# A change to a kernel

A Trainium2 kernel in Tile for eight cores. Each change is traced through the code before it is run; then its result is given, and at the end why.

## The inputs

From the reference program:

~~~python
D_MODEL = 1024
BATCH = 1
SEQ = 512
DEPTH = 2
HEAD_DIM = 64
HEADS_PER_GROUP = 4
GROUP_WIDTH = HEADS_PER_GROUP * HEAD_DIM
N_MIXERS = 4
D_MIX = N_MIXERS * GROUP_WIDTH
MLA_Q_RANK = 192
MLA_KV_RANK = 128
MLA_NOPE_DIM = HEAD_DIM
MLA_ROPE_DIM = 32
MLA_V_DIM = HEAD_DIM
ROPE_THETA = 10000.0
Q_BLOCK = 128
MOBA_BLOCK = 256
MOBA_TOPK = 3
MOBA_Q_CHUNK = 32
CONV_WIDTH = 31
NUM_BUCKETS = 32
MAX_DISTANCE = 1024
NORM_EPS = 1e-6
COLS_MLA = MLA_Q_RANK + MLA_KV_RANK + MLA_ROPE_DIM
COLS_SB = 3 * GROUP_WIDTH
COLS_MOBA = 3 * GROUP_WIDTH
COLS_CONV = 2 * GROUP_WIDTH
COLS_GATE = D_MIX
D_IN_PROJ = COLS_MLA + COLS_SB + COLS_MOBA + COLS_CONV + COLS_GATE
SPLITS = [COLS_MLA, COLS_MLA + COLS_SB, COLS_MLA + COLS_SB + COLS_MOBA,
          COLS_MLA + COLS_SB + COLS_MOBA + COLS_CONV]
kernel_name = "hymba_mla_stickbreak_moba_conformer"
_drawn_inputs = setup_float32
def setup_float32(seed: int = 0) -> dict:
    key = jax.random.key(0)
    ks = jax.random.split(key, 16)
    f32 = jnp.float32
    def nrm(k, shape, fan_in):
        return jax.random.normal(k, shape, f32) * (fan_in ** -0.5)
    def gain(k, shape):
        return 1.0 + 0.05 * jax.random.normal(k, shape, f32)
    return {
        "x": jax.random.normal(ks[0], (BATCH, SEQ, D_MODEL), f32),
        "pre_norm_g": gain(ks[1], (DEPTH, D_MODEL)),
        "w_in": nrm(ks[2], (DEPTH, D_MODEL, D_IN_PROJ), D_MODEL),
        "mla_q_norm_g": gain(ks[3], (DEPTH, MLA_Q_RANK)),
        "mla_w_uq": nrm(ks[4], (DEPTH, MLA_Q_RANK, HEADS_PER_GROUP * (MLA_NOPE_DIM + MLA_ROPE_DIM)), MLA_Q_RANK),
        "mla_kv_norm_g": gain(ks[5], (DEPTH, MLA_KV_RANK)),
        "mla_w_ukv": nrm(ks[6], (DEPTH, MLA_KV_RANK, HEADS_PER_GROUP * (MLA_NOPE_DIM + MLA_V_DIM)), MLA_KV_RANK),
        "rel_bias": 0.2 * jax.random.normal(ks[7], (NUM_BUCKETS, HEADS_PER_GROUP), f32),
        "conv_dw_w": nrm(ks[8], (DEPTH, CONV_WIDTH, GROUP_WIDTH), CONV_WIDTH),
        "conv_dw_b": 0.02 * jax.random.normal(ks[9], (DEPTH, GROUP_WIDTH), f32),
        "conv_ln_g": gain(ks[10], (DEPTH, GROUP_WIDTH)),
        "conv_ln_b": 0.02 * jax.random.normal(ks[11], (DEPTH, GROUP_WIDTH), f32),
        "conv_pw_w": nrm(ks[12], (DEPTH, GROUP_WIDTH, GROUP_WIDTH), GROUP_WIDTH),
        "conv_pw_b": 0.02 * jax.random.normal(ks[13], (DEPTH, GROUP_WIDTH), f32),
        "w_out": nrm(ks[14], (DEPTH, D_MIX, D_MODEL), D_MIX),
        "post_norm_g": gain(ks[15], (DEPTH, D_MODEL)),
    }
def setup_float32(seed=0):
    import zlib
    import numpy as np
    out = dict(_drawn_inputs(seed))
    spreads = {}
    factors = {'mla_q_norm_g': 6.989,
     'mla_kv_norm_g': 3.938,
     'conv_ln_b': 3.807,
     'conv_dw_b': 2.779,
     'conv_pw_b': 3.793}
    for name, (base, spread) in spreads.items():
        noise = np.random.default_rng([zlib.crc32(name.encode()), seed]).standard_normal(out[name].shape)
        drawn = base * np.exp(spread * noise) if base else spread * noise
        out[name] = __import__('jax').numpy.asarray(drawn.astype(out[name].dtype))
    for name, factor in factors.items():
        out[name] = (out[name] * factor).astype(out[name].dtype)
    return out
def setup_inputs():
    return {k: jnp.asarray(v).astype(jnp.bfloat16) for k, v in setup_float32(0).items()}
~~~

## The kernel

This version passes the check below. Parts that the changes do not touch are left out, as marked.

~~~python
import contextlib
import math
import types
import numpy as np
import concourse.bass as bass
from concourse import mybir
from concourse.replica_groups import get_cc_xor_peer_info, get_hbm_peer
BF = mybir.dt.bfloat16
F32 = mybir.dt.float32
F32R = mybir.dt.float32r
ACT = mybir.ActivationFunctionType
OP = mybir.AluOpType
AX = mybir.AxisListType
GROUPS = [list(range(8))]
EPS = 1e-6
NEG = -30000.0
ORDERS = ((
    "K1 K kT xk CV cem ce Q qT xg xx V vsm xv cast lq kmr UQ VM KN vml qm km r12 qmr SM nmb Pb zcm XS x4 "
    "zc TAP cvs Db G CT csrc tc MS nma Pa sp CUM gem ge MT aT PTbA PTbD bst crs sg cn PVO PVS ST oas2 "
    "oas1 to Da AT cv2 PTaA PTaD csem cse GC gecm PVM gec sT obs tm W PW sgc OP1 yc ym OP2 OP3 "
), (
    "K1 K kT xk CV cem ce Q qT xg xx V vsm xv lq kmr UQ VM KN vml qm km r12 qmr SM nmb Pb zcm XS x4 zc "
# ... lines 23 to 25 left out
BUCKET_STARTS = [1, 2, 3, 4, 5, 6, 7, 8, 9, 10, 11, 12, 13, 14, 15, 16,
                 21, 27, 35, 46, 59, 77, 99, 128, 166, 216, 280, 363, 470]
def input_shard_spec():
    return {"x": (None, ("core_a", "core_b", "hbm"), None)}
def bf16_array(a):
    import ml_dtypes
    return np.asarray(a, np.float32).astype(ml_dtypes.bfloat16)
# ... lines 33 to 81 left out
def kernel(tc, ins, outs):
# ... lines 83 to 88 left out
    bvec = nc.dram_tensor("bias_vec", [4096], BF)
# ... lines 90 to 94 left out
    with tc.sbuf_pool(name="sb", bufs=1) as sb, \
            tc.psum_pool(name="ps", bufs=1) as pp, contextlib.ExitStack() as stack:
        def st(name, shape, dt=BF):
            return sb.tile(shape, dt, name=name)
        def tmp(name, shape, dt=BF):
            return sb.tile(shape, dt, name=name, tag=name)
        def bank(b, dt=F32):
            return pp.tile([128, 512 if dt == F32 else 1024], dt, name=f"bank{b}", tag=f"b{b}")
        def order(inst, after, sync=True):
            cls = mybir.DependencyClass.Sync if sync else mybir.DependencyClass.NoSync
            tc.add_manual_dep(inst.ins, after.ins.name,
                              mybir.DependencyInfo(cls, mybir.DependencyReason.DATA), reason="order")
        def load(out, in_, after=None, eng=None):
            d = (eng or nc.sync).dma_start(out=out, in_=in_)
            if after is not None:
                order(d, after)
            return d
        class InOrder:
            def __init__(self, eng):
                self.eng, self.last = eng, None
            def follow(self, inst):
                if self.last is not None:
                    order(inst, self.last, sync=False)
                self.last = inst
                return inst
            def __getattr__(self, name):
                call = getattr(self.eng, name)
                return lambda *a, **k: self.follow(call(*a, **k))
# ... lines 123 to 131 left out
        cb = st("cb", [128, 1280])
        anti = cb[:, 0:128]
        neg_tri, neg_one = cb[:, 128:256], cb[:, 256:384]
        sb_mask = cb[:, 384:640].rearrange("p (k q) -> p k q", k=2)
        ml_mask = cb[:, 640:896]
        far_to_own, own_to_far = cb[:, 896:1024], cb[:, 1024:1152]
        picks = cb[:, 1152:1280].rearrange("p (o t c) -> p o t c", o=2, t=2)
        cf = st("cf", [128, 320], F32)
        junkw = st("junkw", [128, 512])
        x4 = st("x4", [128, 544])
        epst = st("epst", [128, 1], F32)
        pool.memset(junkw[:], 0.0)
        pair = st("pair", [128, 128], F32)
        vec.tensor_copy(pair[:], pair_b)
        def warm(n):
            w = bank(7)
            for _ in range(n):
                pe.matmul(w[:], junkw[:, 0:128], junkw[:], start=True, stop=True)
        warm(6)
        gpre = st("gpre", [128, 2, 512])
        gpost = st("gpost", [128, 2, 512])
        def load_gain(t, src, l, after=None):
            for half in range(2):
                a = src[l:l + 1, 512 * half:512 * half + 512]
                load(out=t[64 * half:64 * half + 64, l], in_=bass.AP(
                    tensor=a.tensor, offset=a.offset, ap=[[0, 64], [1, 512]]), after=after,
                     eng=nc.sync if after or not half else nc.scalar)
        load_gain(gpre, ins["pre_norm_g"], 0)
        nc.scalar.preload_act_table_set("natural_log_exp_and_others")
        def load_gains(after):
            for half in range(2):
                a = ins["post_norm_g"][:, 512 * half:512 * half + 512]
                load(out=gpost[64 * half:64 * half + 64], in_=bass.AP(
                    tensor=a.tensor, offset=a.offset, ap=[[0, 64], [1024, 2], [1, 512]]), after=after)
            load_gain(gpre, ins["pre_norm_g"], 1, after)
        dwraw = st("dwraw", [32, 2, 32])
        oh = sb.tile([33, 1024], BF, name="oh", tag="yn")
        relb = st("relb", [33, 4])
        vec.memset(relb[32:33, :], NEG)
        wms = [st(f"wm{l}", [128, 8, 384]) for l in range(2)]
        wqkvs = [st(f"wqkv{l}", [128, 8, 3, 2, 64]) for l in range(2)]
        wcs = [st(f"wc{l}", [128, 8, 2, 64]) for l in range(2)]
        wghs = [st(f"wgh{l}", [128, 8, 3, 64]) for l in range(2)]
        wgcs = [st(f"wgc{l}", [128, 8, 256]) for l in range(2)]
        wos = [st(f"wo{l}", [128, 8, 1024]) for l in range(2)]
        def wi(l):
            return w_in[l].rearrange("(c p) n -> p c n", p=128)
        def load_wm(l, after=None):
            wm = wms[l]
            load(out=wm[:, :, 0:352], in_=wi(l)[:, :, 0:352], after=after)
        def swap_wm(l):
            wm = wms[l]
            pool.tensor_copy(wm[:, :, 352:368], wm[:, :, 336:352])
            pool.tensor_copy(wm[:, :, 368:384], wm[:, :, 320:336])
        def load_qkv(l, i, after=None):
            for m in range(2):
                d = load(out=wqkvs[l][:, :, i, m, :],
                         in_=wi(l)[:, :, bass.ds(352 + 768 * m + 256 * i + sh * 64, 64)], after=after)
            return d
        def load_wc(l, after=None):
            for i in range(2):
                d = load(out=wcs[l][:, :, i, :], in_=wi(l)[:, :, bass.ds(1888 + 256 * i + sh * 64, 64)],
                         after=after)
            return d
        def load_wg(l, after=None):
            for m in range(3):
                load(out=wghs[l][:, :, m], in_=wi(l)[:, :, bass.ds(2400 + 256 * m + sh * 64, 64)], after=after)
        def load_wgc(l, after=None):
            load(out=wgcs[l][:], in_=wi(l)[:, :, 3168:3424], after=after)
        def load_wo(l, after, parts=range(4)):
            for n in parts:
                if n < 2:
                    load(out=wos[l][64 * n:64 * n + 64, 0:4, :],
                         in_=w_out[l][256 * n + 256:256 * n + 512].rearrange("(h d) n -> d h n", d=64),
                         after=after)
                else:
                    c, row = ((6, 768), (4, 0))[n - 2]
                    load(out=wos[l][:, c:c + 2, :],
                         in_=w_out[l][row:row + 256].rearrange("(c p) n -> p c n", p=128), after=after)
        load_wm(0)
        load_qkv(0, 1)
        glat = st("glat", [128, 2, 3])
        load(out=cf[:], in_=cf_dram[bass.ds(spid, 1)].rearrange("o p n -> (o p) n"))
        pool.memset(x4[:, 0:32], 0.0)
        pool.memset(epst[:], EPS)
        load(out=relb[0:32, :], in_=ins["rel_bias"][:, :], eng=nc.gpsimd)
        load(out=oh[:], in_=oh_dram[:, :], eng=nc.gpsimd)
        load(out=glat[:, :, 0], in_=ins["mla_q_norm_g"][:, 0:128].rearrange("o p -> p o"), eng=nc.gpsimd)
        load(out=glat[0:64, :, 1], in_=ins["mla_q_norm_g"][:, 128:192].rearrange("o p -> p o"), eng=nc.gpsimd)
        load(out=glat[:, :, 2], in_=ins["mla_kv_norm_g"][:, :].rearrange("o p -> p o"), eng=nc.gpsimd)
        load(out=dwraw[0:31], in_=ins["conv_dw_w"][:, :, bass.ds(ppid * 32, 32)].rearrange("l t c -> t l c"),
             eng=nc.gpsimd)
        load(out=dwraw[31:32], eng=nc.gpsimd,
             in_=ins["conv_dw_b"][:, bass.ds(ppid * 32, 32)].rearrange("(o l) c -> o l c", o=1))
        uqa = st("uqa", [128, 2, 96])
        uqb = st("uqb", [64, 2, 96])
        uq = ins["mla_w_uq"]
        ukv = st("ukv", [128, 2, 128])
        bv = sb.tile([4, 1024], BF, name="bv", tag="ge")
        hank = st("hank", [128, 2, 2, 128])
        lnp = st("lnp", [128, 2, 2, 2])
        lnpf = st("lnpf", [128, 2, 2, 2], F32)
        wpw = st("wpw", [128, 2, 2, 256])
        pwb = st("pwb", [128, 2, 2])
        def bias_table():
            for i in range(2):
                ps = bank(5 + i)
                pe.matmul(ps[0:4, :], relb[:], oh[:, 512 * i:512 * i + 512], start=True, stop=True)
                act.copy(bv[:, 512 * i:512 * i + 512], ps[0:4, :])
            act.dma_start(out=bvec[:].rearrange("(h n) -> h n", h=4), in_=bv[:])
        def load_hank(after):
            for half in range(2):
                for pb in range(4):
                    a = bvec[bass.ds(sh * 1024 + 64 * pb + (64 - 64 * shf if half else 32), 1)]
                    load(out=hank[32 * pb:32 * pb + 32, half].rearrange("p j (r a) -> p (j r) a", a=32),
                         in_=bass.AP(tensor=a.tensor, offset=a.offset, ap=[[1, 32], [64, 8], [1, 32]]),
                         after=after)
        def load_mla(after):
            load(out=uqa[:], in_=uq[:, 0:128, bass.ds(sh * 96, 96)].rearrange("l r n -> r l n"), after=after)
            load(out=uqb[:], in_=uq[:, 128:192, bass.ds(sh * 96, 96)].rearrange("l r n -> r l n"), after=after)
            load(out=ukv[:], in_=ins["mla_w_ukv"][:, :, bass.ds(sh * 128, 128)].rearrange("l r n -> r l n"),
                 after=after)
        def load_small(after):
            small = [(lnp[:, n], src.rearrange("l (c p) -> p l c", p=128))
                     for n, src in enumerate((ins["conv_ln_g"], ins["conv_ln_b"]))]
            small.append((pwb[:], ins["conv_pw_b"].rearrange("l (c p) -> p l c", p=128)))
            small.append((wpw[:].rearrange("p l c n -> p (l c) n"),
                          ins["conv_pw_w"].rearrange("l (c p) n -> p (l c) n", p=128)))
            for out, in_ in small:
                load(out=out, in_=in_, after=after)
        ident_r = st("ident_r", [128, 128], F32R)
        vec.tensor_copy(ident_r[:], ident)
        ones = st("ones", [128, 128])
        vec.memset(ones[:], 1.0)
        ones15 = st("ones15", [128, 128])
        vec.memset(ones15[:], 1.5)
        wuqa = st("wuqa", [128, 2, 128], F32R)
        wuqb = st("wuqb", [64, 2, 128], F32R)
        wukv = st("wukv", [128, 2, 128], F32R)
        def cast_mla():
            for dst, src in ((wuqa, uqa), (wuqb, uqb)):
                pool.tensor_copy(dst[:, :, 0:96], src[:])
                pool.tensor_copy(dst[:, :, 96:112], src[:, :, 80:96])
                pool.tensor_copy(dst[:, :, 112:128], src[:, :, 64:80])
            pool.tensor_copy(wukv[:], ukv[:])
        dwts = [st(f"dwt{l}", [128, 9], F32) for l in range(2)]
        wdw = [st(f"wdw{l}", [128, 8, 32]) for l in range(2)]
        def taps_table():
            ps = bank(3)
            for l in range(2):
                for r in range(4):
                    pe.matmul(ps[32 * r:32 * r + 32, 9 * l:9 * l + 9], dwraw[:, l, :],
                              ip[0:32, 256 + 9 * r:265 + 9 * r], start=True, stop=True,
                              tile_position=(0, 32 * r))
            for l in range(2):
                vec.tensor_copy(dwts[l][:], ps[:, 9 * l:9 * l + 9])
            for l in range(2):
                pool.tensor_tensor(wdw[l][:], ip[:, 292:324].unsqueeze(1).to_broadcast([128, 8, 32]),
                                   dwts[l][:, 0:8].unsqueeze(2).to_broadcast([128, 8, 32]), OP.mult)
        def rsqrt(out, in_):
            act.activation(out, in_, ACT.Ln, bias=epst[0:out.shape[0], :])
            act.activation(out, out, ACT.Exp, scale=-0.5)
        def rstd_pair(name, ss):
            ps = bank(3)
            pe.matmul(ps[:, 0:1], pair[:], ss, start=True, stop=True)
            r = tmp(name, [128, 1], F32)
            rsqrt(r[:], ps[:, 0:1])
            return r
        def sum_squares(name, src):
            junk = tmp("sqjunk", [128, 512])
            ss = tmp(name, [128, 1], F32)
            act.activation(junk[:], src, ACT.Square, accum_out=ss[:])
            return ss
        hgs_all = [[st(f"hg{l}{i}", [128, 4, 8, 32]) for i in range(2)] for l in range(2)]
        lgs = [st(f"lg{l}", [128, 3, 8, 64], F32R) for l in range(2)]
        cgs = [st(f"cg{l}", [64, 8, 32]) for l in range(2)]
        obgs = [st(f"obg{l}", [64, 8, 32]) for l in range(2)]
        oags = [st(f"oag{l}", [128, 8, 32]) for l in range(2)]
        ktps = [st(f"ktp{l}", [128, 256]) for l in range(2)]
        xgps = [st(f"xgp{l}", [128, 128]) for l in range(2)]
        vsps = [st(f"vsp{l}", [128, 2, 2, 64]) for l in range(2)]
        xalls = [st(f"xall{i}", [128, 8, 256]) for i in range(2)]
        every = hgs_all[0] + hgs_all[1] + lgs + cgs + obgs + oags + ktps + xgps + vsps + xalls
        evt = st("evt", [1, 24])
        cc = stack.enter_context(
            tc.collective(replica_groups=GROUPS, shared_outs=[t[:] for t in every], sems=20))
        slots = list(cc.sems)
        def broadcast(dst, src, pattern, how):
            recv = slots.pop(0)
            with tc.high_priority():
                inc = cc.remote_dma_broadcast_einops(dst, src, remote_sem=recv, **{how: pattern})
                pool.follow(cc.last_trigger)
                cc.wait_inc(recv, inc, acquire=[dst])
                e = pool.memset(evt[0:1, len(slots):len(slots) + 1], 0.0)
            return e
        def exchange(dst, src):
            recv = slots.pop(0)
            for arm in tc.SwitchCoreId([mybir.EngineType.Pool], n=128):
                peer = get_hbm_peer(arm.pa)
                cc.remote_dma(dst, src, remote_sem=recv, pid=peer.peer_pid,
                              routing_id=peer.peer_routing_id, dma_engine_mask=peer.peer_dma_mask)
            cc.wait_inc(recv, 16, acquire=[dst])
        stats = [st(f"stat{q}", [128, 4], F32) for q in range(2)]
        vec.memset(stats[1][:], 0.0)
        wrow = [4 * (k % 2) + k // 2 for k in range(8)]
        def mm(*a, **k):
            k["skip_group_check"] = True
            return pe.matmul(*a, **k)
        def sig_min(e, v):
            vec.tensor_scalar(e, v, -40.0, None, OP.max)
        def sig_act(e):
            act.activation(e, e, ACT.Exp, scale=-1.0)
            act.activation(e, e, ACT.Ln, bias=1.0)
            act.activation(e, e, ACT.Exp, scale=-1.0)
        def times(out, a, b):
            vec.tensor_tensor(out, a, b, OP.mult)
        xcur = xb[:]
        for l in range(2):
            wm, wqkv, wc, wgh, wgc, wo = wms[l], wqkvs[l], wcs[l], wghs[l], wgcs[l], wos[l]
            if l == 0:
                junk = tmp("yg", [128, 512], F32)
                act.activation(junk[:], xcur, ACT.Square, accum_out=stats[0][:, 3:4])
                rstd = rstd_pair("prs", stats[0][:, 3:4])
                bias_table()
                warm(1)
            h = tmp("h", [128, 512], F32R)
            tps = (bank(2), bank(4))
            hgs = hgs_all[l]
            hts = []
            htl = tmp("htl", [128, 8, 64])
            halves = [slice(256 * i, 256 * i + 256) for i in range(2)]
            for cols in halves:
                vec.scalar_tensor_tensor(h[:, cols], xcur[:, cols], rstd[:], gpre[:, l, cols],
                                               OP.mult, OP.mult)
            for i, cols in enumerate(halves):
                for j in (2 * i, 2 * i + 1):
                    mm(tps[i][:, 128 * (j % 2):128 * (j % 2) + 128], h[:, 128 * j:128 * j + 128], ident_r[:],
                       start=True, stop=True)
                ht8 = st(f"ht{l}{i}", [128, 4, 4, 64])
                ht = ht8[:, :, 0, :]
                (act.copy if i else vec.tensor_copy)(
                    ht, tps[i][:, 0:256].rearrange("p (c r) -> p c r", c=4))
                vec.tensor_copy(ht8[:, :, 1:4, :], ht.unsqueeze(2).to_broadcast([128, 4, 3, 64]))
                e_h = broadcast(hgs[i][:], ht8[:].rearrange("p c h (f a) -> p c (h f) a", f=2),
                                "R p c S a -> S p c R a", how="rearrange")
                hts.append(ht)
            for i in range(2):
                vec.tensor_tensor(
                    htl[:, 4 * i:4 * i + 4], tps[i][:, 0:256].rearrange("p (c r) -> p c r", c=4),
                    hts[i], OP.subtract)
            def own(k):
                return hts[k // 4][:, k % 4, :]
            def full(k):
                return hgs[k // 4], k % 4
            if l == 0:
                swap_wm(0)
                warm(2)
            sg, sgc = tmp("sg", [128, 384]), tmp("sgc", [128, 128])
            gec = tmp("gec", [128, 128], F32)
            def gate_mm(b):
                gcp = bank(b)
                for o in range(2):
                    for k in range(8):
                        mm(gcp[:, 64 * o:64 * o + 64], wgc[:, wrow[k], 128 * o:128 * o + 128], own(k),
                           start=k == 0, stop=k == 7)
                return gcp
            lat = bank(6)
            latv = lat[:, 0:192].rearrange("p (s r) -> p s r", s=3)
            pieces = ((0, 0, 0, 128), (2, 0, 192, 320), (1, 0, 128, 192), (1, 64, 320, 384))
            for n in range(2):
                for s, p0, c0, c1 in pieces:
                    p1 = p0 + c1 - c0
                    for k in range(8):
                        mm(latv[p0:p1, s, :], wm[:, wrow[k], c0:c1], htl[:, k, :] if n else own(k),
                           start=n == 0 and s == 0 and k == 0, stop=k == 7 and n == 1,
                           tile_position=(0, p0))
            lsq = tmp("lsq", [128, 3, 64])
            act.activation(lsq[:], latv, ACT.Square)
            warm(1)
            lst = bank(4)
            mm(lst[:, 0:64], ones[:], lsq[:, 0, :], start=True, stop=False)
            mm(lst[:, 0:64], ones[0:64, :], lsq[0:64, 1, :], start=False, stop=True)
            mm(lst[:, 64:128], ones15[:], lsq[:, 2, :], start=True, stop=True)
            if l == 0:
                taps_table()
                load_wc(0, after=e_h)
                load_qkv(0, 0, after=e_h)
                load_mla(e_h)
                load_qkv(0, 2, after=e_h)
            lrs = tmp("lrs", [128, 2, 64], F32)
            lts = st(f"lts{l}", [128, 3, 64], F32R)
            pool.memset(lts[96:128, 1, :].bitcast(F32), 0.0)
            k1 = tmp("k1", [96, 64], F32)
            k2 = tmp("k2", [96, 64], F32)
            vec.tensor_tensor(k1[64:96, :], latv[64:96, 1, :], cf[64:96, 0:64], OP.mult)
            vec.tensor_tensor(k2[64:96, :], latv[96:128, 1, :], cf[96:128, 0:64], OP.mult)
            vec.tensor_tensor(lts[64:96, 1, :], k1[64:96, :], k2[64:96, :], OP.add)
            act.activation(lrs[:].rearrange("p s r -> p (s r)"), lst[:, 0:128], ACT.Ln,
                                 bias=epst[:], scale=1.0 / 192)
            act.activation(lrs[:], lrs[:], ACT.Exp, scale=-0.5)
            for s, n, r in ((0, 128, 0), (1, 64, 0), (2, 128, 1)):
                vec.scalar_tensor_tensor(lts[0:n, s, :], latv[0:n, s, :], glat[0:n, l, s:s + 1],
                                               lrs[0:n, r, :], OP.mult, OP.mult)
            lg = lgs[l]
            e_l = broadcast(lg[:], lts[:], "R p s a -> S p s R a", how="repeat")
            if l == 0:
                load(out=cb[:], in_=cb_src[:, :], after=e_l)
                load_hank(e_l)
                load_wg(0, e_l)
                load_small(e_l)
                load_wgc(0, after=e_l)
                load_gains(e_l)
                load_wo(0, e_l, (0,))
            else:
                load_wg(1, e_l)
                load_qkv(1, 2, after=e_l)
                load_wgc(1, after=e_l)
                load_wo(1, e_l, (0,))
            lgq = tmp("lgq", [128, 2, 8, 32], F32R)
            class Softmax:
                def __init__(self, tag):
                    self.tag = tag
                def maxes(self):
                    self.nm = tmp(f"nm{self.tag}", [128, 2], F32)
                    for t, s in enumerate(self.s):
                        vec.tensor_reduce(self.nm[:, t:t + 1], s, AX.X, OP.max, negate=True)
                def exps(self):
                    self.rs = tmp(f"rs{self.tag}", [128, 2], F32)
                    self.P = tmp(f"P{self.tag}", [128, 768])
                    for t, (s, lo, n) in enumerate(zip(self.s, (0, 256), (256, 512))):
                        act.activation(self.P[:, lo:lo + n], s, ACT.Exp,
                                       bias=self.nm[:, t:t + 1], accum_out=self.rs[:, t:t + 1])
                def norm(self):
                    vec.reciprocal(self.rs[:], self.rs[:])
                    self.D = tmp(f"D{self.tag}", [128, 2, 128])
                    vec.tensor_tensor(self.D[:], ident.unsqueeze(1).to_broadcast([128, 2, 128]),
                                      self.rs[:].unsqueeze(2).to_broadcast([128, 2, 128]), OP.mult)
                def transposes(self, banks):
                    P, D = self.P, self.D
                    self.pa, self.pb = bank(banks[0]), bank(banks[1])
                    for kb in range(2):
                        mm(self.pa[:, 256 * kb:256 * kb + 128], P[:, 128 * kb:128 * kb + 128], D[:, 0, :],
                           start=True, stop=True)
                        mm(self.pa[:, 256 * kb + 128:256 * kb + 256], P[:, 256 + 128 * kb:384 + 128 * kb],
                           D[:, 1, :], start=True, stop=True)
                    for kb in range(2, 4):
                        mm(self.pb[:, 128 * (kb - 2):128 * (kb - 1)], P[:, 256 + 128 * kb:384 + 128 * kb],
                           D[:, 1, :], start=True, stop=True)
                    self.PT = tmp(f"PT{self.tag}", [128, 768])
                def copy_a(self):
                    act.copy(self.PT[:, 0:512], self.pa[:])
                def copy_b(self):
                    vec.tensor_copy(self.PT[:, 512:768], self.pb[:, 0:256])
            def pv(b, v, PT):
                o = bank(b)
                for kb in range(4):
                    for t in range(2):
                        if kb < 2:
                            src = PT[:, 256 * kb + 128 * t:256 * kb + 128 * t + 128]
                        elif t:
                            src = PT[:, 256 + 128 * kb:384 + 128 * kb]
                        else:
                            continue
                        mm(o[64 * t:64 * t + 64, 0:128], v(kb), src, start=kb == 0,
                           stop=kb == (3 if t else 1), tile_position=(0, 64 * t))
                return o
            def gated(dst, o, m):
                for t in range(2):
                    times(dst[:, 4 * t:4 * t + 4].rearrange("p s a -> p (s a)"), o[64 * t:64 * t + 64, 0:128],
                          sg[64 * t:64 * t + 64, 128 * m:128 * m + 128])
            v = types.SimpleNamespace()
            moba, mla = Softmax("b"), Softmax("a")
            kT, qT = st(f"kT{l}", [128, 256]), tmp("qT", [128, 256])
            ce, xg = tmp("ce", [128, 128], F32), st(f"xg{l}", [128, 128])
            ktp, xgp, vsp = ktps[l], xgps[l], vsps[l]
            zns = (512, 256)
            zcs = [tmp(f"zc{i}", [128, n], F32) for i, n in enumerate(zns)]
            sps = [tmp(f"sp{i}", [128, n]) for i, n in enumerate(zns)]
            km, qm = tmp("km", [96, 512], F32R), tmp("qm", [96, 256], F32R)
            r1, r2 = tmp("r1", [96, 256], F32), tmp("r2", [96, 256], F32)
            vml, vsm = tmp("vml", [128, 4, 64]), st(f"vsm{l}", [128, 2, 2, 64])
            cvs, aT = tmp("cvs", [128, 128]), tmp("aT", [128, 768])
            ge = tmp("gate", [128, 384], F32)
            bst, bag, crs = tmp("bst", [64, 6], F32), tmp("bag", [64, 2], F32), tmp("crs", [64, 1], F32)
            cn = tmp("cn", [64, 256])
# ... lines 517 to 525 left out
            def zreg(kb, t):
                if kb < 2:
                    return v.z[0][:, 256 * kb + 128 * t:256 * kb + 128 * t + 128]
                return v.z[1][:, 128 * (kb - 2):128 * (kb - 2) + 128]
            def spreg(kb, t):
                if kb < 2:
                    return sps[0][:, 256 * kb + 128 * t:256 * kb + 128 * t + 128]
                return sps[1][:, 128 * (kb - 2):128 * (kb - 2) + 128]
            class Step:
                def K1():
                    v.kps = bank(2)
                    keys(range(4))
                def K():
                    keys(range(4, 8))
                def kT():
                    act.copy(kT[:], v.kps[:, 0:256])
                def xk():
                    exchange(ktp[:], kT[:])
                def xx():
                    exchange(xgp[:], xg[:])
                def xv():
                    exchange(vsp[:], vsm[:])
                def lq():
                    pool.tensor_copy(lgq[:], lg[:, 0:2, :, bass.ds(phf * 32, 32)])
                def Q():
                    v.qps = getattr(v, "qps", None) or bank(3)
                    for k in range(8):
                        hg, kk = full(k)
                        mm(v.qps[:, 0:256], wqkv[:, wrow[k], 0].rearrange("p m d -> p (m d)"),
                           hg[:, kk], start=k == 0, stop=k == 7)
                def qT():
                    act.mul(qT[:], v.qps[:, 0:256], 0.125)
                def CV():
                    v.cp = bank(4)
                    for i in (1, 0):
                        for k in range(8):
                            hg, kk = full(k)
                            for t in range(2):
                                mm(v.cp[64 * t:64 * t + 64, 128 * i:128 * i + 128], wc[:, wrow[k], i, :],
                                   hg[:, kk, 4 * t:4 * t + 4, :], start=k == 0, stop=k == 7,
                                   tile_position=(0, 64 * t))
                def cem():
                    sig_min(ce[:], v.cp[:, 128:256])
                def ce():
                    sig_act(ce[:])
                def xg():
                    times(xg[:], v.cp[:, 0:128], ce[:])
                def SM():
                    v.z = (bank(0), bank(1))
                    moba.s = (bank(5)[:, 0:256], bank(6)[:])
                    def keyt(kb, p0):
                        return (ktp if kb % 2 else kT)[p0:p0 + 64, 128 * (kb // 2):128 * (kb // 2) + 128]
                    def sb(kb):
                        out, t0 = (v.z[0][:, 256 * kb:256 * kb + 256], 0) if kb < 2 else (zreg(kb, 1), 128)
                        mm(out, keyt(kb, 0), qT[0:64, t0:256], start=kb in (0, 2), stop=False,
                           tile_position=(0, 0))
                    def mo(kb):
                        for t in range(kb // 2, 2):
                            mm(moba.s[t][:, 128 * kb:128 * kb + 128], qT[64:128, 128 * t:128 * t + 128],
                               keyt(kb, 64), start=kb == 0, stop=False, tile_position=(64, 0))
# ... lines 586 to 590 left out
                    for t in (1, 0):
                        mm(moba.s[t], anti, hank[:, :, 1 - t:2, :].rearrange("p h j x -> p j h x"),
                           start=False, stop=True)
                def zcm():
                    for zc, z, n in zip(zcs, v.z, zns):
                        vec.tensor_scalar(zc[:], z[:, 0:n], 30.0, None, OP.min)
                def zc():
                    for zc in zcs:
                        act.activation(zc[:], zc[:], ACT.Exp)
                        act.activation(zc[:], zc[:], ACT.Ln, bias=1.0)
                def sp():
                    for sp, zc, z, n in zip(sps, zcs, v.z, zns):
                        vec.tensor_tensor(sp[:], z[:, 0:n], zc[:], OP.max)
                nmb, Pb, Db = moba.maxes, moba.exps, moba.norm
                def UQ():
                    v.ups = getattr(v, "ups", None) or bank(3)
                    mm(v.ups[:, 0:256], wuqa[:, l, :], lgq[:, 0], start=True, stop=False)
                    mm(v.ups[:, 0:256], wuqb[:, l, :], lgq[0:64, 1], start=False,
                       stop=True)
                def KN():
                    v.knp = bank(2)
                    mm(v.knp[:], wukv[:, l, :], lg[:, 2], start=True, stop=True)
                def VM():
                    v.ups = getattr(v, "ups", None) or bank(3)
                    for t in range(4):
                        mm(v.ups[:, 256 + 64 * t:320 + 64 * t],
                           lg[:, 2, 2 * t:2 * t + 2, :].rearrange("p r a -> p (r a)"),
                           wukv[:, l, 64:128], start=True, stop=True)
                def kmr():
                    pool.tensor_copy(km[64:96, :].rearrange("p (r a) -> p r a", r=8), lg[64:96, 1])
                def km():
                    act.copy(km[0:64, :], v.knp[0:64, :])
                def qm():
                    act.mul(qm[0:64, :], v.ups[0:64, 0:256], 96 ** -0.5)
                def r12():
                    vec.tensor_tensor(r1[64:96, :], v.ups[64:96, 0:256], cf[64:96, 64:320], OP.mult)
                    vec.tensor_tensor(r2[64:96, :], v.ups[96:128, 0:256], cf[96:128, 64:320], OP.mult)
                def qmr():
                    vec.tensor_tensor(qm[64:96, :], r1[64:96, :], r2[64:96, :], OP.add)
                def vml():
                    vec.tensor_copy(vml[:], v.ups[:, 256:512].rearrange("p (t d) -> p t d", t=4))
                def XS():
                    v.xs = bank(4)
                    mm(v.xs[:, 0:4], junkw[:, 0:128], junkw[:, 0:4], start=True, stop=False)
                    for data, far in ((xg, 0), (xgp, 1)):
                        for off in range(2):
# ... lines 637 to 649 left out
                def x4():
                    vec.tensor_copy(x4[:, 32:544], v.xs[:])
                def TAP():
                    v.cv = bank(4)
                    for g in range(8):
                        for j in range(4):
                            c0 = 32 + 128 * j - 4 * g
                            mm(v.cv[32 * j:32 * j + 32, 0:128], wdw[l][:, g, :], x4[:, c0:c0 + 128],
                               start=g == 0, stop=g == 7, tile_position=(0, 32 * j))
                def cvs():
                    act.activation(cvs[:], v.cv[:, 0:128], ACT.Identity, bias=dwts[l][:, 8:9])
                def CT():
                    v.ctp = bank(4, BF)
                    for i in range(2):
                        pe.transpose(v.ctp[0:64, 128 * i:128 * i + 128], cvs[:, 64 * i:64 * i + 64], ident)
                def csrc():
                    vec.tensor_copy(
                        csrc[:].rearrange("p (j i) c -> p i j c", i=2),
                        v.ctp[0:64, 0:256].rearrange("p (i j c) -> p i j c", i=2, j=4))
                def cast():
                    cast_mla()
                def tc():
                    e = broadcast(cg[:], csrc[:], "R p S a -> S p R a", how="rearrange")
                    if l == 0:
                        load_wo(0, e, (1, 2, 3))
                    else:
                        load_wo(1, e, (1, 2, 3))
                def V():
                    v.qps = getattr(v, "qps", None) or bank(3)
                    for t in range(2):
                        for k in range(8):
                            hg, kk = full(k)
                            mm(v.qps[:, 256 + 128 * t:384 + 128 * t],
                               hg[:, kk, 4 * t:4 * t + 4, :].rearrange("p r a -> p (r a)"),
                               wqkv[:, wrow[k], 2].rearrange("p m d -> p (m d)"), start=k == 0, stop=k == 7)
                def vsm():
                    vec.tensor_copy(vsm[:].rearrange("p t m d -> p (t m d)"), v.qps[:, 256:512])
                def MS():
                    mla.s = (bank(3)[:, 0:256], bank(2)[:])
                    for t, s in enumerate(mla.s):
                        mm(s, qm[:, 128 * t:128 * t + 128], km[:, 0:256 + 256 * t], start=True, stop=False)
                        mm(s[:, 256 * t:256 * t + 256], ident, ml_mask, start=False, stop=True)
                nma, Pa, Da = mla.maxes, mla.exps, mla.norm
                def CUM():
                    za, zb = v.z
                    mm(za[:, 0:256], neg_tri, sps[0][:, 0:256], start=False, stop=False)
                    mm(za[:, 0:256], far_to_own, sps[0][:, 256:512], start=False, stop=False)
                    mm(za[:, 256:512], neg_tri, sps[0][:, 256:512], start=False, stop=False)
                    mm(za[:, 256:512], own_to_far, sps[0][:, 0:256], start=False, stop=False)
                    for kb in range(2):
                        for k2 in (2, 3):
                            mm(zreg(kb, 1), neg_one, spreg(k2, 1), start=False, stop=k2 == 3)
                    mm(zb[:, 0:256], neg_tri, sps[1][:], start=False, stop=False)
                    mm(zb[:, 0:128], far_to_own, sps[1][:, 128:256], start=False, stop=True)
                    mm(zb[:, 128:256], own_to_far, sps[1][:, 0:128], start=False, stop=True)
                def aT():
                    act.activation(aT[:, 0:512], v.z[0][:], ACT.Exp)
                    act.activation(aT[:, 512:768], v.z[1][:, 0:256], ACT.Exp)
                def MT():
                    moba.transposes((6, 5))
                PTbA, PTbD = moba.copy_a, moba.copy_b
                def AT():
                    mla.transposes((2, 3))
                PTaA, PTaD = mla.copy_a, mla.copy_b
                def G():
                    v.gp = bank(7)
                    for m in (1, 2, 0):
                        for k in range(8):
                            for t in range(2):
                                mm(v.gp[64 * t:64 * t + 64, 128 * m:128 * m + 128], wgh[:, wrow[k], m],
                                   full(k)[0][:, full(k)[1], 4 * t:4 * t + 4, :], start=k == 0, stop=k == 7,
                                   tile_position=(0, 64 * t))
                def gem():
                    sig_min(ge[:], v.gp[:, 0:384])
                def ge():
                    sig_act(ge[:])
                def sg():
                    times(sg[:], v.gp[:, 0:384], ge[:])
                def PVS():
                    v.osb = pv(0, lambda kb: values(kb, 0), aT)
                def PVO():
                    v.omo = pv(6, lambda kb: values(kb, 1), moba.PT)
                def PVM():
                    v.oml = pv(1, lambda kb: vml[:, kb, :], mla.PT)
                def oas1():
                    gated(oas[0:64], v.osb, 1)
                def oas2():
                    gated(oas[64:128], v.omo, 2)
                def to():
                    broadcast(oag[:], oas[:], "R p S a -> S p R a", how="rearrange")
                def obs():
                    gated(obs[:], v.oml, 0)
                def tm():
                    e = broadcast(obg[:], obs[:], "R p S a -> S p R a", how="rearrange")
                    if l == 0:
                        load_wm(1, after=e)
                        load_qkv(1, 1, after=e)
                        load_qkv(1, 0, after=e)
                        load_wc(1, after=e)
                        swap_wm(1)
                def bst():
                    vec.bn_stats(bst[:], cgf)
                    vec.bn_aggr(bag[:], bst[:])
                def crs():
                    rsqrt(crs[:], bag[:, 1:2])
                def cn():
                    vec.tensor_scalar(cn[:], cgf, bag[:, 0:1], crs[:], OP.subtract, OP.mult)
                    if l == 0:
                        vec.tensor_copy(lnpf[:], lnp[:])
                def ST():
                    v.stp = bank(4, BF)
                    for c in range(2):
                        pe.transpose(v.stp[:, 64 * c:64 * c + 64], cn[:, 128 * c:128 * c + 128],
                                     ident[0:64, 0:64])
                def cv2():
                    for c in range(2):
                        vec.tensor_scalar(cv2[:, c, :], v.stp[:, 64 * c:64 * c + 64], lnpf[:, 0, l, c:c + 1],
                                          lnpf[:, 1, l, c:c + 1], OP.mult, OP.add)
                def csem():
                    sig_min(cse[:], cv2f)
                def cse():
                    sig_act(cse[:])
                def sT():
                    pool.tensor_tensor(sT[:].rearrange("p c r -> p (c r)"), cv2f, cse[:], OP.mult)
                def GC():
                    v.gcp = gate_mm(6)
                def gecm():
                    sig_min(gec[:], v.gcp[:, 0:128])
                def gec():
                    sig_act(gec[:])
                def sgc():
                    times(sgc[:], v.gcp[:, 0:128], gec[:])
                def PW():
                    v.pw = bank(4)
                    for o in range(2):
                        for c in range(2):
                            mm(v.pw[:, 64 * o:64 * o + 64], wpw[:, l, c, 128 * o:128 * o + 128], sT[:, c, :],
                               start=c == 0, stop=c == 1)
                def yc():
                    for o in range(2):
                        vec.scalar_tensor_tensor(yc[:, o, :], v.pw[:, 64 * o:64 * o + 64], pwb[:, l, o:o + 1],
                                                 sgc[:, 64 * o:64 * o + 64], OP.add, OP.mult)
                def ym():
                    obv = obg[:].rearrange("p (g o f) a -> p g o (f a)", g=2, o=2)
                    for o in range(2):
                        vec.tensor_copy(ym[64 * o:64 * o + 64], obv[:, :, o, :])
                def OP1():
                    v.yps = (bank(2), bank(5))
                    out_proj(0, 4)
                def OP2():
                    out_proj(4, 6)
                def OP3():
                    out_proj(6, 8)
                def W():
                    warm(2)
            def values(kb, m):
                return (vsp if kb % 2 else vsm)[:, kb // 2, m, :]
            def keys(ks):
                for k in ks:
                    hg, kk = full(k)
                    mm(v.kps[:, 0:256], wqkv[:, wrow[k], 1].rearrange("p m d -> p (m d)"), hg[:, kk],
                       start=k == 0, stop=k == 7)
            def out_proj(lo, hi):
                for q in range(2):
                    for n in range(lo, hi):
                        y, c = chunks[n]
                        for half in range(2):
                            c0 = 512 * half + 256 * q
                            mm(v.yps[q][64 * half:64 * half + 64, 0:256], y, wo[:, c, c0:c0 + 256],
                               start=n == 0, stop=n == 7, tile_position=(0, 64 * half))
            for name in ORDERS[l].split():
                if "." in name:
                    name, part = name.split(".")
                getattr(Step, name)()
            yps = v.yps
            junks = [tmp(f"sqjunk{n}", [128, 256]) for n in range(3)]
            yg = tmp("yg", [128, 512], F32)
            def squares(src, q, c):
                act.activation(junks[c // 2][:], src, ACT.Square, accum_out=stats[q][:, c:c + 1])
            def scaled(q):
                vec.tensor_tensor(yg[:, halves[q]], yps[q][:, 0:256], gpost[:, l, halves[q]], OP.mult)
                if l == 0:
                    vec.tensor_tensor_reduce(junks[2][:], yg[:, halves[q]], xcur[:, halves[q]], 2.0, 0.0,
                                             OP.mult, OP.add, stats[q][:, 1:2])
            def pooled(c0, c1, b=3):
                ps = bank(b)
                for q in range(2):
                    mm(ps[:, 0:c1 - c0], pair[:], stats[q][:, c0:c1], start=q == 0, stop=q == 1)
                return ps
            scaled(0)
            squares(yps[1][:, 0:256], 1, 0)
            scaled(1)
            squares(yps[0][:, 0:256], 0, 0)
            warm(3)
            sp_ = pooled(0, 1)
            r = tmp("yr", [128, 1], F32)
            if l == 0:
                for q in range(2):
                    squares(yg[:, halves[q]], q, 2)
                rsqrt(r[:], sp_[:, 0:1])
                warm(1)
                sp_ = pooled(1, 4, 4)
                warm(6)
                spc = tmp("spc", [128, 3], F32)
                vec.tensor_copy(spc[:], sp_[:, 0:3])
                spe = tmp("spe", [128, 1], F32)
                vec.tensor_scalar(spe[:], spc[:, 2:3], EPS, None, OP.add)
                tt = tmp("ytt", [128, 1], F32)
                vec.scalar_tensor_tensor(tt[:], spc[:, 1:2], r[:], spc[:, 0:1], OP.mult, OP.add)
                rstd = tmp("yrstd", [128, 1], F32)
                act.activation(rstd[:], tt[:], ACT.Ln, bias=spe[:], scale=r[:])
                act.activation(rstd[:], rstd[:], ACT.Exp, scale=-0.5)
            else:
                rsqrt(r[:], sp_[:, 0:1])
            xn = st(f"xn{l}", [128, 512], F32 if l == 0 else BF)
            for cols in halves:
                vec.scalar_tensor_tensor(xn[:, cols], yg[:, cols], r[:], xcur[:, cols], OP.mult, OP.add)
            xcur = xn[:]
        finals = [slots.pop(0) for _ in range(2)]
        for arm in tc.SwitchCoreId([mybir.EngineType.Pool, mybir.EngineType.SP]):
            rank = arm.logical % 8
            first = arm.logical - rank
            peers = [get_cc_xor_peer_info(first + r, r, node_id_4=arm.node_id_4) for r in range(8)]
            to = peers[rank]
            for i in range(2):
                cc.remote_dma(xalls[i][:, rank, :], xcur[:, 256 * i:256 * i + 256], remote_sem=finals[i],
                              pid=to.peer_pid, routing_id=to.peer_routing_id, dma_engine_mask=to.peer_dma_mask)
            if rank == 0:
                for i in range(2):
                    cc.wait_inc(finals[i], sum(p.peer_dma_mask.bit_count() for p in peers), acquire=[xalls[i][:]])
                    for half in range(2):
                        lo = 512 * half + 256 * i
                        nc.sync.dma_start(out=outs[0][0][:, lo:lo + 256].rearrange("(r p) d -> p r d", p=64),
                                          in_=xalls[i][64 * half:64 * half + 64])
~~~

## The check

Each version is built for the chip and then run in the instruction-level simulator with its race detector on. The run must end, and the outputs must be finite and agree with the reference within bounds. A version can fail by a data race, a semaphore race, a deadlock, NaN or inf, wrong values, a read of memory that it has not written, or a refusal by the build. The simulator fills memory that was never written with NaN and refuses most reads of bytes that still belong to an earlier tile. Tile gives a tile its slot at its first write; tiles of one tag take their slots in the order in which the code first writes them, while other ready work may be reordered; a deadlock over slots is found when the kernel is built.

## Change 1, to the kernel above

~~~diff
--- before.py
+++ after.py
@@ -314,12 +314,13 @@
         every = hgs_all[0] + hgs_all[1] + lgs + cgs + obgs + oags + ktps + xgps + vsps + xalls
         evt = st("evt", [1, 24])
         cc = stack.enter_context(
-            tc.collective(replica_groups=GROUPS, shared_outs=[t[:] for t in every], sems=20))
+            tc.collective(replica_groups=GROUPS, shared_outs=[t[:] for t in every], sems=21))
         slots = list(cc.sems)
+        local = slots.pop()
         def broadcast(dst, src, pattern, how):
             recv = slots.pop(0)
             with tc.high_priority():
-                inc = cc.remote_dma_broadcast_einops(dst, src, remote_sem=recv, **{how: pattern})
+                inc = cc.remote_dma_broadcast_einops(dst, src, remote_sem=recv, local_sem=local, **{how: pattern})
                 pool.follow(cc.last_trigger)
                 cc.wait_inc(recv, inc, acquire=[dst])
                 e = pool.memset(evt[0:1, len(slots):len(slots) + 1], 0.0)
@@ -328,7 +329,7 @@
             recv = slots.pop(0)
             for arm in tc.SwitchCoreId([mybir.EngineType.Pool], n=128):
                 peer = get_hbm_peer(arm.pa)
-                cc.remote_dma(dst, src, remote_sem=recv, pid=peer.peer_pid,
+                cc.remote_dma(dst, src, remote_sem=recv, local_sem=local, pid=peer.peer_pid,
                               routing_id=peer.peer_routing_id, dma_engine_mask=peer.peer_dma_mask)
             cc.wait_inc(recv, 16, acquire=[dst])
         stats = [st(f"stat{q}", [128, 4], F32) for q in range(2)]
@@ -865,6 +866,7 @@
             for cols in halves:
                 vec.scalar_tensor_tensor(xn[:, cols], yg[:, cols], r[:], xcur[:, cols], OP.mult, OP.add)
             xcur = xn[:]
+        cc.wait_inc(local, 16 * 18, block_collective=True)
         finals = [slots.pop(0) for _ in range(2)]
         for arm in tc.SwitchCoreId([mybir.EngineType.Pool, mybir.EngineType.SP]):
             rank = arm.logical % 8
~~~

### Trace

1. The diff, hunk by hunk.
 - `sems=20` becomes `sems=21`, and `local = slots.pop()` takes the last semaphore off the list.
 - `broadcast` passes `local_sem=local`. Destination, source, pattern and `recv` are unchanged.
 - `exchange` passes `local_sem=local` inside its `SwitchCoreId` arms.
 - After the layer loop, `cc.wait_inc(local, 16 * 18, block_collective=True)` is added. No tile, pool tag, bank or shape changes.

2. Does the extra pop starve a receive slot? `slots` starts with 21 entries, and `slots.pop()` removes the tail, leaving 20. Layer 0 pops from the front: two `e_h` broadcasts (i = 0, 1), one `e_l`, then steps `xk`, `xx`, `xv`, `tc`, `to`, `tm`. That is 3 + 6 = 9. Layer 1 makes the same three sends outside the steps. The tail of its `ORDERS` string is left out, so its six step sends are not all visible. The old budget was 20 with `finals` taking two, which agrees with 9 + 9 + 2. The list ends exactly empty, and `local` is never handed out as a `recv`.

3. Do the `evt` columns move? The memset writes column `len(slots)` after the front pop. The first broadcast sees 19, as it did with 20 semaphores and no tail pop. Later values are likewise unchanged, and `evt` is [1, 24], so the access stays inside.

4. How high does `local` count? Sends carrying it per layer: broadcasts `hgs[0]`, `hgs[1]`, `lg`, `cg`, `oag`, `obg` make six, and exchanges `ktp`, `xgp`, `vsp` make three. At 16 each, layer 0 ends at 144 and layer 1 at 288 = 16 * 18. The two final `remote_dma` calls have no `local_sem`, so they cannot push it past 288.

5. Is 16 the local increment of every send? For the exchange, the remote side waits for `16`, and only one arm of `SwitchCoreId` runs on a core, so 128 traced arms still give one send. For the broadcast, the remote amount is the returned `inc`, which is not printed, and the local amount is not printed either. The Trainium skill's DMA engine page says a DMA's completion counts to 16 across the engines, with the issuer making up the rest when fewer are used. That fits one full 16 per send, though it does not prove it for the broadcast helper. A smaller amount would leave the last wait unmet; a larger one would let it pass early. This remains the main uncertainty.

6. Can several sends in flight on one semaphore make a wait ambiguous? The same page warns that two DMAs sharing a semaphore can fill each other's count, so an intermediate threshold proves nothing about either one. Here the only wait on `local` is for 288. With a total of 288, every one of the 18 sends must contribute its whole 16 before the wait passes. No smaller subset meets it, and nothing in the printed code increments or clears `local` afterwards.

7. Could the wait stand ahead of a send it needs? It is written after both layers, hence after the eighteenth trigger in program order, and it carries `block_collective=True`. It has no `acquire` tile, so its place rests on collective order rather than on a data edge. The builder's handling of that flag is not printed. By its name it holds later collective work, which here is only the `finals` sends. Those do not raise `local`, so the wait does not depend on what it holds back.

8. Does waiting on every core form a cycle between cores? A local completion needs the core's own sends to finish. The sends write fixed destinations such as `hgs[i]` and `ktp`, separate for each layer. No send of the eighteen follows this wait on any core, so a core paused there owes its peers only the `finals`, and rank 0 waits for those later. Each core reaches 288 from its own eighteen sends, and the dependence runs one way.

9. Sources and races: visible sources such as `ht{l}{i}`, `lts{l}`, `kT{l}`, `xg{l}` and `vsm{l}` have a name per layer. The declarations of `csrc`, `oas` and `obs` fall outside the printed lines. The change adds no write to any of them.

10. Weighing: slots, columns and the sum 9 + 9 = 18 agree. The riskiest new access is the shared `local`; the single full-total wait `16 * 18` closes it, provided the broadcast adds 16 locally. A different increment, or a misplaced wait, would be met as a hang first, with a semaphore race next. The forecast is a pass.

Verdict before the run: it passes the check (chance of passing: 66 in 100).

### Result

The version passed the check.

## Why change 1 passed

A near version failed with a semaphore race:

~~~text
concourse.bass_interp.WorkerRaceCondition: Worker process crashed during simulation: 2 (exit code 1), 3 (exit code 1), 4 (exit code 1), 5 (exit code 1), 6 (exit code 1), 7 (exit code 1), 8 (exit code 1)
Worker 2 raised bass_rust.SemaphoreRace: Pool (I-9993) clears semaphore 121:collective_20_88 from 288 to 0 but is not ordered after these increments of it, which may then land after it:
Pool (I-235) (incremented it to 16)
Pool (I-243) (incremented it to 32)
Pool (I-364) (incremented it to 48)
Pool (I-435) (incremented it to 64)
Pool (I-613) (incremented it to 80)
Pool (I-760) (incremented it to 96)
Pool (I-1080) (incremented it to 112)
Pool (I-1157) (incremented it to 128)
[cut]
~~~

From that version to this one:

~~~diff
--- before.py
+++ after.py
@@ -867,4 +867,5 @@
                 vec.scalar_tensor_tensor(xn[:, cols], yg[:, cols], r[:], xcur[:, cols], OP.mult, OP.add)
             xcur = xn[:]
+        cc.wait_inc(local, 16 * 18, block_collective=True)
         finals = [slots.pop(0) for _ in range(2)]
         for arm in tc.SwitchCoreId([mybir.EngineType.Pool, mybir.EngineType.SP]):
~~~

The place that could most easily have broken is the end of the kernel, where the new semaphore `local` is cleared. Eighteen sends carry `local_sem=local`: six broadcasts and three exchanges per layer, over two layers. The near version, which differs only in lacking `cc.wait_inc(local, 16 * 18, block_collective=True)`, passes that semaphore to the same eighteen sends, but nothing waits for its increments: no count is announced for it, so the wait at the end of the kernel does not cover it either. Waits on `recv` count arrivals in this core's buffers, which does not order the completions of its own sends.

The message reports the result: Pool `I-9993` "clears semaphore 121:collective_20_88 from 288 to 0 but is not ordered after these increments". The printed increments run 16, 32, ... 128, so each send adds 16, and 18 * 16 = 288. The semaphore is `local`: every other slot is popped for one receive count, that of one broadcast or exchange or, for `finals`, that of eight sends to rank 0, so no other can reach 288, and the added line is the only difference.

The rule, from the message, is that a clear must be ordered after every increment that it clears. In the passing version the line runs as a Pool wait, through `block_collective=True`, and its threshold is the full total, so no increment can be outstanding afterwards. The DMA page's warning about sharing a semaphore does not bite, because no intermediate value is waited for.

On a chip. No chip run of this version is shown, and a pass in the simulator leaves that open.

The trace in hindsight. The forecast was right. Steps 4 and 6 decided it: 9 + 9 sends of 16 give 288, and a single wait for the full total leaves nothing outstanding. Step 6 looked for a later clear in the printed code alone and missed the one Pool makes, `I-9993` in the near version's message, so the purpose of the added line went unstated; step 10 feared a misplaced wait rather than a missing one. Step 5's doubt about the broadcast's local amount is settled by the message's steps of 16 and its 288. Step 7 guessed at `block_collective=True`: it is a Pool wait that holds this collective's later sends, signals and waits, so its "only the `finals` sends" left out rank 0's waits on `finals`. Step 2 rested on the left-out tail of layer 1's `ORDERS`; 288 fits its count.

To carry over. When sends gain a `local_sem`, check that some wait reaches the full sum of its increments before the semaphore is cleared at the end; waits on the receive semaphores do not cover it.
